# A change to a kernel

A Trainium2 kernel in Tile. Each change is traced through the code before it is run; then its result is given, and at the end why.

## The inputs

From the reference program:

~~~python
D_MODEL = 1024
BATCH = 1
SEQ = 1024
DEPTH = 2
DEC_BATCH = 8
DEC_SEQ = 1
PAST_LEN = 8192
PAGE_SIZE = 128
N_A_LAYERS = (DEPTH + 1) // 2
N_C_LAYERS = DEPTH // 2
A_HEADS = 4
A_DK = 128
A_DV = 128
A_KW = A_HEADS * A_DK
A_WIDTH = A_HEADS * A_DV
A_CHUNK = 32
B_WIDTH = D_MODEL - A_WIDTH
SC_WIDTH = 3
EVEN_SPLITS = (A_KW, 2 * A_KW, 2 * A_KW + A_WIDTH, 2 * A_KW + 2 * A_WIDTH,
               2 * A_KW + 2 * A_WIDTH + B_WIDTH, 2 * A_KW + 2 * A_WIDTH + 2 * B_WIDTH)
IN_EVEN = 2 * A_KW + 2 * A_WIDTH + 3 * B_WIDTH
M_INNER = 2 * D_MODEL
M_HEADDIM = 64
M_HEADS = M_INNER // M_HEADDIM
M_STATE = 128
M_GROUPS = 4
M_HPG = M_HEADS // M_GROUPS
M_CONV = 4
M_CHUNK = 64
M_GN = M_GROUPS * M_STATE
M_CONV_DIM = M_INNER + 2 * M_GN
IN_ODD = M_INNER + M_CONV_DIM + M_HEADS
D_FF = 4 * D_MODEL
EPS = 1e-6
kernel_name = 'hybrid_hgrn2_shortconv_ssd_step'
~~~

The reference program's inputs, by name, type and shape:

~~~text
x_prompt: float32 [1, 1024, 1024]
x_sample: float32 [8, 1, 1024]
c_prompt: float32 [1, 1024]
c_sample: float32 [8, 1024]
state_hgrn: float32 [1, 8, 4, 128, 128]
state_shortconv: float32 [1, 8, 2, 512]
state_ssm: float32 [1, 8, 32, 64, 128]
state_mconv: float32 [1, 8, 3, 3072]
ada_w: float32 [2, 1024, 6144]
ada_b: float32 [2, 6144]
norm_mix: float32 [2, 1024]
norm_mlp: float32 [2, 1024]
norm_final: float32 [1024]
w_in_even: float32 [1, 1024, 3584]
hgrn_lb: float32 [2, 512]
hgrn_gnorm: float32 [1, 128]
sc_w: float32 [1, 3, 512]
w_out_even: float32 [1, 1024, 1024]
w_in_odd: float32 [1, 1024, 5152]
mconv_w: float32 [1, 4, 3072]
mconv_b: float32 [1, 3072]
dt_bias: float32 [1, 32]
a_log: float32 [1, 32]
d_skip: float32 [1, 32]
m_norm: float32 [1, 2048]
w_out_odd: float32 [1, 2048, 1024]
mlp_w1: float32 [2, 1024, 4096]
mlp_w2: float32 [2, 4096, 1024]
~~~

## The kernel

This version passes the check below. Parts that the changes do not touch are left out, as marked.

~~~python
from contextlib import ExitStack
import concourse.bass as bass
import concourse.tile as tile
from concourse import mybir
from concourse._compat import with_exitstack
F32 = mybir.dt.float32
F32R = mybir.dt.float32r
BF16 = mybir.dt.bfloat16
I32 = mybir.dt.int32
AF = mybir.ActivationFunctionType
ALU = mybir.AluOpType
P = 128
D = 1024
KT = 8
T = 1024
NS = 8
TT = T + NS
EPS = 1e-6
NFF = 32
BLK = ((0, 256, 256), (256, 264, 256), (520, 512, 512), (0, 520, 512))
HALF = (0, 0, 1, 0)
HALF_BLKS = ((0, 1), (2,))
HALF_N = (520, 512)
OFF = (0, 256, 0, 0)
GRP = ((0,), (1,), (2,), (0, 1))
W2 = 524
N2, N3E, N3O, N3M = 8, 14, 6, 8
AHEAD = 3
RATE_A, RATE_B, RATE_E = 0.9, 0.7, 1.0
FLUSH = 1
_V = {}
# ... lines 32 to 36 left out
NV = _n
CM = {"ident": (0, 128), "cmask": (128, 128), "dmask": (256, 128), "sel": (384, 16)}
NCM = 400
def unit_order():
    o = []
    head = lambda h: 2 * [("e", h), ("e", 4 + h), ("e", 8 + h), ("e", 12 + h)]
    o += head(0) + head(1) + head(2) + [("eo", 0), ("eo", 1)] + head(3)
    o += [("e", 20), ("e", 24), ("e", 21), ("e", 25), ("eo", 2), ("eo", 3), ("e", 16), ("e", 17)]
    o += [("e", 22), ("e", 26), ("e", 23), ("e", 27), ("eo", 4), ("eo", 5), ("e", 18), ("e", 19), ("eo", 6), ("eo", 7)]
    for l in range(2):
        if l == 1:
            o += odd_order()
        for c in range(NFF // 4):
            o += [(f"w1{l}", 4 * c + j) for j in range(4)] + [(f"w2{l}", 4 * c + j) for j in range(4)]
    return o
def odd_order():
    bcx = lambda i: [("o", 32 + i % 4), ("o", 36 + i % 4)] + [("o", 16 + 4 * (i % 4) + m) for m in range(4)]
    z = lambda i: [("o", 4 * (i % 4) + m) for m in range(4)]
    out = lambda i: [("oo", 4 * (i % 4) + m) for m in range(4)]
    o = [("dt", 0)] + bcx(0)
    for i in range(8):
        if i == 3:
            o += z(3) + out(2) + [("dt", 0)] + bcx(4)
        else:
            o += (bcx(i + 1) if i < 7 else []) + z(i) + (out(i - 1) if i else [])
    return o + out(7)
HX = TT // 2
NPAIR = NFF // 2
LEAD, TAIL = 8, 2
PROD = (1, 6, 7, 5, 2, 4, 3)
ENDS = range(LEAD), range(NPAIR - TAIL, NPAIR)
SPLIT = {p for r in ENDS for p in r}
FRONT = [[(p, q) for p in r for q in (1, 2)] for r in ENDS]
BACK = lambda r, qs=PROD: [(p, q) for p in r for q in qs if p not in SPLIT or q not in (1, 2)]
AREST = (BACK(range(2, NPAIR - TAIL - 2)) + FRONT[1] + BACK(range(NPAIR - TAIL - 2, NPAIR - 1))
         + BACK((NPAIR - 1,), (6, 7, 4, 5, 3)))
AOPS = FRONT[0] + BACK((0, 1), (6, 7)) + BACK((0, 1), (5, 4, 3)) + AREST
APREP = (FRONT[0] + BACK((0,), (6, 7, 4, 3)) + BACK((1,), (6, 7)) + BACK((0, 1), (5,)) + BACK((1,), (4, 3)) + AREST)
APOS = {o: i for i, o in enumerate(APREP)}
def pair_tiles(p):
    return 8 * (p // 4) + p % 4, 8 * (p // 4) + p % 4 + 4
def work_order():
    o = []
    units = unit_order()
    for l in range(2):
        first = units.index((f"w1{l}", 0))
        o += units[:first] if l == 0 else odd_order()
        o += [(f"a{l}", j) for j in range(len(APREP) // 2)]
        for c in range(NFF // 4):
            o += [(f"w2{l}", 4 * c + j) for j in ((2, 3, 0, 1) if c == 0 else range(4))]
    return o
class Background:
    def __init__(self):
        self.gens = []
        self.width, self.rate, self.due = 2, 1.0, 0.0
    def add(self, g, first=False):
        self.gens.insert(0 if first else len(self.gens), g)
        return g
    def step(self, g):
        if next(g, self) is self:
            self.gens.remove(g)
    def tick(self, n=1):
        self.due += n * self.rate
        while self.due >= 1.0:
            self.due -= 1.0
            for g in self.gens[:self.width]:
                self.step(g)
    def drain(self, *which):
        for g in which:
            while g in self.gens:
                self.step(g if self.width == 1 else self.gens[0])
@with_exitstack
def kernel_body(ctx: ExitStack, tc: tile.TileContext, A: dict):
    nc = tc.nc
    V, S, PE = nc.vector, nc.scalar, nc.tensor
    cst = ctx.enter_context(tc.tile_pool(name="cst", bufs=1))
    big = ctx.enter_context(tc.tile_pool(name="big", bufs=1))
    wp = ctx.enter_context(tc.tile_pool(name="wp", bufs=1))
    tp = ctx.enter_context(tc.tile_pool(name="tp", bufs=1))
    dr = ctx.enter_context(tc.tile_pool(name="dr", bufs=1, space=bass.MemoryType.DRAM))
# ... lines 117 to 121 left out
    def phase(ectx, name, n3=0, extra_w=0, nff=2):
        ph.pool = ectx.enter_context(tc.tile_pool(name=name, bufs=1))
        ph.n3, ph.extra_w, ph.nw, ph.nff = n3, extra_w, 0, nff
    def psum(ectx, name, npg=4, npsm=4, npd=0):
        ph.ps = ectx.enter_context(tc.tile_pool(name="ps" + name, bufs=1, space=bass.MemoryType.PSUM))
        ph.npg, ph.npsm, ph.npd = npg, npsm, npd
    def t2(w=W2, dt=F32):
        t = tp.tile([P, W2], dt, name="t2", tag="t2", bufs=N2)
        return t[:, :w]
    def t3(w=W2, dt=F32):
        t = ph.pool.tile([P, W2], dt, name="t3", tag="t3", bufs=ph.n3)
        return t[:, :w]
    def sm(w):
        t = tp.tile([P, 64], F32, name="sm", tag="sm", bufs=6)
        return t[:, :w]
    def pd():
        return ph.ps.tile([P, 2, 512], F32, name="pd", tag="pd", bufs=ph.npd)
    def pg():
        if not ph.npg:
            return pd()[:, 0]
        return ph.ps.tile([P, 512], F32, name="pg", tag="pg", bufs=ph.npg)
    def psm():
        if not ph.npsm:
            return pd()[:, 0]
        return ph.ps.tile([P, 512], F32, name="psm", tag="psm", bufs=ph.npsm)
    def dma(out, in_):
        nc.sync.dma_start(out=out, in_=in_)
    def dma_aux(out, in_):
        tc.keep_in_program_order(nc.gpsimd.dma_start(out=out, in_=in_))
    bg = Background()
    cv = cst.tile([P, NV], F32, name="cv")
    cm = cst.tile([P, NCM], F32, name="cm")
    ct = cst.tile([P, KT, 32], F32, name="ct")
    dma(ct, A["cT"])
    dma(cv, A["cvec"])
    dma(cm, A["cmat"])
    def vec(name, i=0, w=1):
        o = _V[name][0]
        return cv[:, o + i:o + i + w]
# ... lines 161 to 164 left out
    ones = cst.tile([P, P], F32, name="ones")
    V.memset(ones, 1.0)
    scanm = cst.tile([P, 512], BF16, name="scanm")
    V.memset(scanm, 1.0)
    V.memset(scanm.rearrange("p (a t) -> p a t", t=64)[:, :, 0:1], 0.0)
    epst = cst.tile([P, 1], F32, name="epst")
    V.memset(epst, EPS)
    def new_x(dt=F32):
        return big.tile([P, KT, TT], dt, name="x", tag="x")
    x = new_x()
    table = [None]
    def act(out, in_, func, **kw):
        if func in (AF.Exp, AF.Ln):
            if table[0] != "le":
                tc.keep_in_program_order(S.preload_act_table_set("natural_log_exp_and_others"))
                table[0] = "le"
        elif func in (AF.Sigmoid, AF.Silu):
            table[0] = func
        S.activation(out, in_, func, **kw)
    mod = cst.tile([P, 96, 9], F32, name="mod")
    act(ct, ct, AF.Silu)
    def ada_gen(l, alloc, groups, depth=1):
        todo = []
        for g, ch in enumerate(groups):
            if len(ch) == 4:
                todo += [(g, [(c, k) for c in ch]) for k in range(KT)]
            else:
                todo += [(g, [(c, k + r) for c in ch for r in range(2)]) for k in range(0, KT, 2)]
        raws = []
        def load():
            if todo:
                g, parts = todo.pop(0)
                rs = [alloc(512) for _ in range(4)]
                for raw, (c, k) in zip(rs, parts):
                    dma(raw, A["ada"][12 * l + c][:, k * 512:k * 512 + 512])
                raws.append((g, rs, [k for _, k in parts]))
        for _ in range(depth):
            load()
        yield
        for g, ch in enumerate(groups):
            n = KT if len(ch) == 4 else KT // 2
            pt = psm()
            for i in range(n):
                gg, rs, ks = raws.pop(0)
                assert gg == g
                for j in (3, 0, 1, 2):
                    mm = PE.matmul(pt[32 * j:32 * j + 32], ct[:, ks[j]], rs[j], start=i == 0, stop=i == n - 1,
                                   tile_position=(0, 32 * j))
                    if j < 3 or pinned[0]:
                        tc.keep_in_program_order(mm)
                load()
                yield
            st = alloc(512)
            S.copy(st, pt)
            pm = psm()
            for q in range(4):
                mm = PE.transpose(pm[:, q * P:q * P + P], st[:, q * P:q * P + P], ident)
                if pinned[0]:
                    tc.keep_in_program_order(mm)
            d = 4 * (ch[1] - ch[0])
            i0 = 48 * l + 4 * ch[0]
            w = len(ch)
            to = lambda a: a.rearrange("p (j q) b -> p j q b", q=4)[:, ::d // 4]
            bias = vec("adab", i0, d * (w - 1) + 4).rearrange("p (j q) -> p j q", q=4)[:, ::d // 4].unsqueeze(3) \
                .broadcast_to([P, w, 4, 9])
            out = to(mod[:, i0:i0 + d * (w - 1) + 4, :])
            if w == 4:
                V.tensor_add(out, pm.rearrange("p (q j b) -> p j q b", q=4, j=4)[:, :, :, 0:9], bias)
            else:
                pv = pm.rearrange("p (q j r b) -> p r j q b", q=4, j=2, r=2)
                tmp = alloc(72).rearrange("p (j q b) -> p j q b", j=2, q=4)
                V.tensor_add(tmp, pv[:, 0, :, :, 0:9], bias)
                V.tensor_add(out, pv[:, 1, :, :, 0:9], tmp)
            yield
    ada, ada_rate = [iter(())], [1]
    pinned = [False]
    def ada_steps(n):
        for _ in range(n):
            next(ada[0], None)
    def mi(l, comp):
        return l * 48 + comp * 8
    def make_amod(l, comp, nname, a=None, ks=slice(0, KT)):
        if a is None:
            a = cst.tile([P, KT, 9], F32, name="am", tag="am", bufs=2)
        i, n = mi(l, comp) + ks.start, ks.stop - ks.start
        V.tensor_scalar(a[:, ks], mod[:, i:i + n, :], -0.5, -0.5, op0=ALU.mult, op1=ALU.add)
        V.tensor_mul(a[:, ks], a[:, ks], vec(nname, l * 8 + ks.start, n).unsqueeze(2).broadcast_to([P, n, 9]))
        return a
    order = work_order()
    WIDX = {}
    for u in unit_order():
        if u not in WIDX:
            WIDX[u] = len(WIDX)
    wpos = [0]
    units = []
    limit = [0]
    def load_unit(kind, idx):
        raw = wp.tile([P, 1024], F32, name="raw", tag="raw", bufs=2)
        dma(raw, A["W"][WIDX[(kind, idx)]])
        return raw
    asrc = {}
    def operand(l, p, q):
        key = (l, p)
        m1, m2 = pair_tiles(p)
        if key not in asrc:
            r = asrc[key] = {}
            w = load_unit(f"w1{l}", m1)
# ... lines 272 to 275 left out
            r[4] = a22
            r[5], r[6] = t3(512), t3(512)
            V.tensor_add(r[5], a21, a22)
            V.tensor_add(r[6], r[5], a11)
            r["a"] = a11, a12, a21, r[6]
        r = asrc[key]
        if q in (7, 3):
            a11, a12, a21, s2 = r["a"]
            r[q] = t3(512)
            V.tensor_add(r[q], *((a11, a21) if q == 7 else (a12, s2)))
        return r.pop(q)
    def prep(kind, idx, raw=None):
        pool, sfx, n = wp, "", 3
# ... lines 289 to 292 left out
        if (kind[:2], idx) == ("w2", NFF - 1):
            t = big.tile([P, 4160], F32R, name="wx", tag="hB", bufs=2)
            hi, lo = t[:, 0:1024], t[:, 1024:2048]
            raw = load_unit(kind, idx)
            S.copy(hi, raw)
            V.tensor_sub(lo, raw, hi.bitcast(F32))
            return hi, lo
        hi = pool.tile([P, 1024], F32R, name="whi", tag="whi" + sfx, bufs=n)
        lo = pool.tile([P, 1024], F32R, name="wlo", tag="wlo" + sfx, bufs=n)
        if kind[0] == "a":
            l, ops = int(kind[1]), APREP[2 * idx:2 * idx + 2]
            if ops in ([(p, 1), (p, 2)] for p in SPLIT):
                raw = load_unit(f"w1{l}", pair_tiles(ops[0][0])[0])
                S.copy(hi, raw)
                V.tensor_sub(lo, raw, hi.bitcast(F32))
                return hi, lo
            for i in range(2):
                src = operand(l, *ops[i])
                c = slice(512 * i, 512 * i + 512)
                S.copy(hi[:, c], src)
                V.tensor_sub(lo[:, c], src, hi[:, c].bitcast(F32))
            return hi, lo
        if raw is None:
            raw = load_unit(kind, idx)
        S.copy(hi, raw)
        V.tensor_sub(lo, raw, hi.bitcast(F32))
        return hi, lo
    def need(kind, idx):
        i = wpos[0]
        assert order[i] == (kind, idx), (i, order[i], kind, idx)
        wpos[0] += 1
        ada_steps(ada_rate[0])
        while len(units) <= min(i + AHEAD, max(i, limit[0] - 1)):
            units.append(prep(*order[len(units)]))
        u, units[i] = units[i], None
        return u
    def mm3(pt, trip, first=True, last=True):
        n = len(trip)
        for i, (wh, wl, xh, xl) in enumerate(trip):
            mm = PE.matmul(pt, wh, xh, start=first and i == 0, stop=False)
            if pinned[0]:
                tc.keep_in_program_order(mm)
            PE.matmul(pt, wh, xl, start=False, stop=False)
            PE.matmul(pt, wl, xh, start=False, stop=last and i == n - 1)
    def new_h(hf, tag=None):
        n = HALF_N[hf]
        tag = tag or ("hA", "hB")[hf]
        hh = big.tile([P, KT, n], F32R, name="hh", tag=tag, bufs=2, padded_shape=[P, KT, 520])
        hl = big.tile([P, KT, n], F32R, name="hl", tag=tag, bufs=2, padded_shape=[P, KT, 520])
        return hh, hl
    H = [None, None]
    hgen = {}
    def hsl(k, b):
        n, hf, o = BLK[b][1], HALF[b], OFF[b]
        return H[hf][0][:, k, o:o + n], H[hf][1][:, k, o:o + n]
    def h_trip(unit, b, ks=range(KT)):
        hi, lo = unit
        return [(hi[:, k * P:k * P + P], lo[:, k * P:k * P + P]) + hsl(k, b) for k in ks]
    def gemm_h(unit, b):
        pt = pg()[:, :BLK[b][1]]
        mm3(pt, h_trip(unit, b))
        return pt
    def rms(sq, n):
        out = []
        for o, w in ((0, n),) if n <= 512 else ((0, 256), (256, n - 256)):
            pt = psm()
            PE.matmul(pt[:, :w], ones, sq[:, o:o + w], start=True, stop=True)
            out.append((o, w, pt))
        return out
    def newton(pts, n, cnt, l=None):
        l = t2(n) if l is None else l
        v = t2(n)
        for o, w, pt in pts:
            act(l[:, o:o + w], pt[:, :w], AF.Ln, bias=epst, scale=1.0 / cnt)
            S.activation(v[:, o:o + w], pt[:, :w], AF.Identity, bias=epst, scale=1.0 / cnt)
        act(l, l, AF.Exp, scale=-0.5)
        q = t2(n)
        S.activation(q, l, AF.Square)
        V.tensor_mul(q, q, v)
        V.scalar_tensor_tensor(l, q, 3.0, l, op0=ALU.subtract, op1=ALU.mult)
        return l
    class Norm:
        def __init__(self, b):
            self.b, self.acc, self.prev = b, None, None
        def add(self, m):
            s, n, _ = BLK[self.b]
            if self.acc is None:
                self.acc = t2(n)
                S.activation(self.acc, x[:, m, s:s + n], AF.Square)
            else:
                q = t2(n)
                S.activation(q, x[:, m, s:s + n], AF.Square)
                V.tensor_add(self.acc, self.acc, q)
        def rstd(self, r=None):
            s, n, _ = BLK[self.b]
            return newton(rms(self.acc, n), n, D, r)
        def finish(self, am, shi):
            for _ in self.finish_gen(am, shi):
                pass
        def finish_gen(self, am, shi, r=None, k0=0, k1=KT):
            s, n, npr = BLK[self.b]
            if r is None:
                r = self.rstd()
            o = OFF[self.b]
            hh, hl = H[HALF[self.b]]
            def samples():
                nk = k1 - k0
                q = sm(nk * NS).rearrange("p (k b) -> p k b", b=NS)
                V.tensor_mul(q, x[:, k0:k1, 512:520], r[:, npr:n].unsqueeze(1).broadcast_to([P, nk, NS]))
                V.tensor_mul(q, q, am[:, k0:k1, 1:9])
                V.tensor_add(q, q, mod[:, shi + k0:shi + k1, 1:9])
                hs = hh[:, k0:k1, o + npr:o + n]
                S.copy(hs, q)
                V.tensor_sub(hl[:, k0:k1, o + npr:o + n], q, hs.bitcast(F32))
            for k in range(k0, k1):
                if k0 + 1 == k1 - 3 == k and npr < n:
                    samples()
                q = t2(npr)
                V.scalar_tensor_tensor(q, x[:, k, s:s + npr], am[:, k, 0:1], r[:, :npr], op0=ALU.mult, op1=ALU.mult)
                hs = hh[:, k, o:o + npr]
                S.activation(hs, q, AF.Identity, bias=mod[:, shi + k, 0:1])
                V.scalar_tensor_tensor(hl[:, k, o:o + npr], q, mod[:, shi + k, 0:1], hs.bitcast(F32),
                                       op0=ALU.add, op1=ALU.subtract)
                if k % 2:
                    yield
            if k1 - k0 == KT and npr < n:
                samples()
    class Resid:
        def __init__(self, gi):
            self.gi = gi
            self.acc = tp.tile([P, KT, NS], F32, name="racc", tag="racc", bufs=2)
            V.memset(self.acc, 0.0)
        def add(self, m, b, pt):
            s, n, npr = BLK[b]
            V.scalar_tensor_tensor(x[:, m, s:s + npr], pt[:, :npr], mod[:, self.gi + m, 0:1], x[:, m, s:s + npr],
                                   op0=ALU.mult, op1=ALU.add)
            if npr < n:
                V.tensor_add(self.acc[:, m, :], pt[:, npr:n], self.acc[:, m, :])
        def fin_sample(self, m):
            V.tensor_mul(self.acc[:, m, :], self.acc[:, m, :], mod[:, self.gi + m, 1:9])
            V.tensor_add(x[:, m, 512:520], x[:, m, 512:520], self.acc[:, m, :])
    def out_tile(ws, srcs, res, m, b):
        n = BLK[b][1]
        pt = pg()
        mm3(pt[:, :n], [w + s(b) for w, s in zip(ws, srcs)])
        res.add(m, b, pt[:, :n])
    def out_seq(ws, srcs, res):
        seq = [(m, b) for m in range(KT) for b in range(3)]
        seq[:6] = [(0, 0), (0, 1), (1, 0), (1, 1), (0, 2), (1, 2)]
        for i, (m, b) in enumerate(seq):
            out_tile(ws(m), srcs, res, m, b)
            if i % 2:
                bg.tick()
    def late(nm, gen):
        for m in range(KT):
            nm.add(m)
            if m % 2:
                yield
        for _ in range(4):
            yield
        yield from gen
    def out_last(ws, srcs, res, grps, last, lazy=()):
        for g in grps:
            nm = Norm(g) if last(g) else None
            for m in range(KT):
                for b in GRP[g]:
                    out_tile(ws(m), srcs, res, m, b)
                if 1 in GRP[g]:
                    res.fin_sample(m)
                if nm and g not in lazy:
                    nm.add(m)
                if g != 0 or m == 1:
                    bg.tick()
            if nm:
                gen = last(g)(nm)
                hgen[g] = bg.add(late(nm, gen) if g in lazy else gen)
    def rows(units):
        return lambda m: [(hi[:, m * P:m * P + P], lo[:, m * P:m * P + P]) for hi, lo in units]
    def quads(units):
        return lambda m: [(units[m // 2][0][:, c:c + P], units[m // 2][1][:, c:c + P])
                          for c in range(m % 2 * P, 1024, 256)]
    FW = 1040
    def new_ff():
        return (ph.pool.tile([P, FW], F32R, name="ffh", tag="ffh", bufs=ph.nff),
                ph.pool.tile([P, FW], F32R, name="ffl", tag="ffl", bufs=ph.nff))
    def ff_src(ff):
        return lambda b: (ff[0][:, BLK[b][0]:BLK[b][0] + BLK[b][1]], ff[1][:, BLK[b][0]:BLK[b][0] + BLK[b][1]])
    def split_to(hi, lo, src):
        S.copy(hi, src)
        V.tensor_sub(lo, src, hi.bitcast(F32))
    M = {}
    xd = dr.tile([P, KT, TT], F32, name="xd")
    def spill(b):
        s, n, _ = BLK[b]
        for k in range(0, KT, 2):
            dma_aux(xd[:, k:k + 2, s:s + n], x[:, k:k + 2, s:s + n])
    def mlp_norm(nm, am, shi, r=None):
        b = nm.b
        s, n, npr = BLK[b]
        if b == 3:
            M["B1"] = [big.tile([P, KT, HX], F32R, name="hh", tag="hA", bufs=2, padded_shape=[P, KT, 520])
                       for _ in range(2)]
        if r is None:
            r = nm.rstd()
            yield
        if npr < n:
            q = x[:, :, 512:520]
            V.tensor_mul(q, q, r[:, npr:n].unsqueeze(1).broadcast_to([P, KT, NS]))
            V.tensor_mul(q, q, am[:, :, 1:9])
            V.tensor_add(q, q, mod[:, shi:shi + 8, 1:9])
        for k in range(KT):
            q = x[:, k, s:s + npr]
            V.scalar_tensor_tensor(q, q, am[:, k, 0:1], r[:, :npr], op0=ALU.mult, op1=ALU.mult)
            S.activation(q, q, AF.Identity, bias=mod[:, shi + k, 0:1])
            if b == 3:
                split_to(M["B1"][0][:, k], M["B1"][1][:, k], x[:, k, 0:HX])
            if k % 2:
                yield
    def mlp_sums():
        hs = lambda k, i: x[:, k, i * HX:i * HX + HX]
        Q = [big.tile([P, KT, HX], F32R, name="hh", tag="hB", bufs=2, padded_shape=[P, KT, 520]) for _ in range(2)]
        R = [ph.pool.tile([P, KT, HX], F32R, name="hr", tag="hr", bufs=2, padded_shape=[P, KT, 520]) for _ in range(2)]
# ... lines 515 to 533 left out
    def mlp_more_sums():
        hs = lambda k, i: x[:, k, i * HX:i * HX + HX]
        h2 = lambda k, i: x[:, k:k + 2, i * HX:i * HX + HX]
        o2 = lambda t, k: (t[0][:, k:k + 2], t[1][:, k:k + 2])
        Q, R = M["Q"], M["R"]
# ... lines 539 to 544 left out
        for k in range(4):
            V.tensor_sub(ts[k], hs(k, 0), hs(4 + k, 0))
        yield
        X = M["X"] = new_x(F32R)
# ... lines 549 to 553 left out
    def mlp(l, res, last, lorder=(3, 2), more=None):
        nonlocal x
        bg.width = 1
        fd = [dr.tile([P, 2, TT], F32R, name="fd", tag=f"fd{i}") for i in range(NFF)]
# ... lines 558 to 560 left out
        def ff_out(m, half, src, sign):
# ... lines 562 to 564 left out
            if stage[0] is None:
                hi, lo = t2(HX, F32R), t2(HX, F32R)
                split_to(hi, lo, r)
                for i, a in enumerate((hi, lo)):
                    dma_aux(fd[m][:, i, half * HX:half * HX + HX], a)
            else:
# ... lines 571 to 575 left out
        def product(w, q, pt):
            o, (hi, lo) = w
            for hb in range(2):
                c = slice(hb * HX // 2, (hb + 1) * HX // 2)
                mm3(pt[:, hb, 0:HX // 2], [(hi[:, o + k * P:o + k * P + P], lo[:, o + k * P:o + k * P + P],
                                            M[q][k][0][:, c], M[q][k][1][:, c]) for k in range(4)])
        def load_ff(c):
            pool, tag = ((big, "hA"), (ph.pool, "hr"), (big, "hB"), (ph.pool, "hr"), (big, "hB"), (ph.pool, "hr"),
                         (big, "hA"), (ph.pool, "hr"))[c]
            ffs = [pool.tile([P, 4, FW], F32R, name="ffc", tag=tag, bufs=2) for _ in range(2)]
            yield ffs
            for j in range(4):
                for i in range(2):
                    dma_aux(ffs[i][:, j, 0:TT], fd[4 * c + j][:, i])
                    yield
        def kept(p):
            if p in SPLIT and p not in saved:
                saved[p] = t3(HX)
                dma_aux(saved[p], keep[p])
        got, ffs = [], None
        for i, (p, q) in enumerate(AOPS):
# ... lines 597 to 624 left out
            if q == 1:
                U[p, 1] = t2(HX)
                S.copy(v2(U[p, 1]), pv)
                if p in SPLIT:
                    keep[p] = dr.tile([P, HX], F32, name="kept", tag=f"kept{p}")
# ... lines 630 to 662 left out
        NCH = NFF // 4
# ... lines 664 to 682 left out
    lbt = cst.tile([P, 4], F32, name="lbt")
    lbo = cst.tile([P, 4], F32, name="lbo")
    def hgrn_consts():
        e = sm(8)
        mx = sm(4)
        V.tensor_max(mx, vec("lb", 0, 4), vec("lb", 4, 4))
        V.tensor_sub(e[:, 0:4], vec("lb", 0, 4), mx)
        V.tensor_sub(e[:, 4:8], vec("lb", 4, 4), mx)
        act(e, e, AF.Exp)
        V.tensor_add(mx, e[:, 0:4], e[:, 4:8])
        V.reciprocal(mx, mx)
        V.tensor_mul(lbt, e[:, 4:8], mx)
        V.tensor_scalar(lbo, lbt, -1.0, 1.0, op0=ALU.mult, op1=ALU.add)
    gnh = cst.tile([P, 1], F32, name="gnh")
    scs = cst.tile([P, 4, NS, 2], F32, name="scs")
    scp_o = cst.tile([P, 4, 2], F32, name="scp_o")
    def unit_gemm(unit, blks, evac):
        for b in blks:
            pt = gemm_h(unit, b)
            evac(b, OFF[b], BLK[b][1], pt)
            bg.tick(BLK[b][2] // 256)
    def hgrn_gen(h, hf, st, carry, ff):
# ... lines 705 to 707 left out
        if hf == 0:
            stt = ph.pool.tile([P, NS * P], F32, name="hst", tag="hst", bufs=1)
# ... lines 710 to 719 left out
        B = f[:, :512]
        V.tensor_tensor_scan(B, scanm, B, 0.0, op0=ALU.mult, op1=ALU.add)
# ... lines 722 to 775 left out
        if hf == 0:
            vd = dr.tile([NS, P], F32, name="vd", tag="vd", bufs=2)
# ... lines 778 to 842 left out
        V.scalar_tensor_tensor(r, r, gnh, g, op0=ALU.mult, op1=ALU.mult)
# ... lines 844 to 854 left out
                def ev(b, o, n, pt):
                    d = st["new" + name][:, o:o + n]
                    if func is None:
                        S.copy(d, pt)
                    else:
                        act(d, pt, func)
                    if name == "g":
                        V.tensor_mul(d, d, pt)
                    if b != 0:
                        st[name] = st.pop("new" + name)
                return ev
            def run(name, kind_idx, func):
                u = need(*kind_idx)
                unit_gemm(u, HALF_BLKS[hf], evac(name, func))
# ... lines 869 to 872 left out
                def part(i, ks):
                    for k in ks:
                        for b, pt in pts[i]:
                            mm3(pt, h_trip(us[i], b, (k,)), k == 0, k == KT - 1)
# ... lines 877 to 910 left out
        def ev_c(b, o, n, pt):
            S.copy(cgs[HALF[b]][:, o:o + n], pt)
# ... lines 913 to 941 left out
    def conv_gate(outs, ff):
        def ev(b, o, n, pt):
            s = BLK[b][0]
            c = outs[HALF[b]][:, o:o + n]
            V.tensor_mul(c, pt, c)
            split_to(ff[0][:, s:s + n], ff[1][:, s:s + n], c)
        return ev
    def even_mixer(res, last, rest):
# ... lines 950 to 964 left out
        turn = [0]
        def alloc(w):
            turn[0] += 1
            return t2(w) if turn[0] % 2 else t3(w)
        ada[0] = ada_gen(0, alloc, ((6, 7, 8, 9), (10, 11)))
# ... lines 970 to 987 left out
    na = cst.tile([P, 1], F32, name="na")
# ... lines 989 to 991 left out
    def dtile(w=136):
        t = ph.pool.tile([P, 136], F32, name="dtr", tag="dtr", bufs=4)
        return t[:, :w]
    def odd_dt(hf, o):
        u = need("dt", 0)
        nt = 128 if hf else 136
        raw = dtile(nt)
        hs3 = ph.pool.tile([P, 4, P], F32, name="hs3", tag="hs3", bufs=2)
        def ev(b, oo, n, pt):
            r0 = OFF[b] // P
            for rr in range(BLK[b][2] // P):
                r = r0 + rr
                S.activation(raw[32 * r:32 * r + 32, 0:P], pt[32 * r:32 * r + 32, rr * P:rr * P + P], AF.Identity,
                             bias=vec("dtb")[32 * r:32 * r + 32])
            if b == 1:
                S.activation(raw[:, P:nt], pt[:, 256:264], AF.Identity, bias=vec("dtb"))
# ... lines 1008 to 1011 left out
        V.tensor_scalar(q, e, 2.0, None, op0=ALU.add)
# ... lines 1013 to 1018 left out
        V.scalar_tensor_tensor(q, q, 1.0, z, op0=ALU.add, op1=ALU.mult)
        V.tensor_scalar(q, q, 2.0, None, op0=ALU.mult)
        dtt = z
        V.scalar_tensor_tensor(dtt, raw, 0.0, q, op0=ALU.max, op1=ALU.add)
        da = e
        V.tensor_scalar(da, dtt, na, None, op0=ALU.mult)
        cs = raw
        V.tensor_tensor_scan(cs[:, 0:P], ones, da[:, 0:P], 0.0, op0=ALU.mult, op1=ALU.add)
        csd = dr.tile([P, P], F32, name="csd", tag="csd", bufs=2)
# ... lines 1028 to 1030 left out
        esd = dr.tile([P, P], F32, name="esd", tag="esd", bufs=2)
        dma(esd, ecs)
        cdd = dr.tile([P, 1], F32, name="cdd", tag="cdd", bufs=2)
# ... lines 1034 to 1039 left out
        if hf == 0:
            sd = dr.tile([2, 32, NS], F32, name="sd")
# ... lines 1042 to 1045 left out
            o.dts = ph.pool.tile([P, 2, 16, NS], F32, name="dts")
# ... lines 1047 to 1050 left out
        def rest():
            yield
            yield
            pt = psm()
            PE.transpose(pt[:, 0:P], dtt[:, 0:P], ident)
            PE.transpose(pt[:, P:2 * P], cs[:, 0:P], ident)
            PE.transpose(pt[:, 2 * P:3 * P], dl, ident)
            o.nat = hs3[:, 0:3]
            V.tensor_copy(o.nat.rearrange("p a t -> p (a t)"), pt[:, 0:3 * P])
# ... lines 1060 to 1062 left out
        raw = t3(n + 3)
        acc = dst
        w = lambda tap: vec("mcw", tap * 24 + t)
        bias = vec("mcb", t)
# ... lines 1067 to 1070 left out
        def ev(b, o, nb, pt):
            S.copy(raw[:, 3 + o:3 + o + nb], pt)
            S.activation(acc[:, o:o + nb], pt, AF.Identity, bias=bias, scale=w(3))
            if b == 0:
                return
            for tap in (2, 1, 0):
                V.scalar_tensor_tensor(acc[:, 0:512], raw[:, tap:tap + 512], w(tap), acc[:, 0:512],
                                       op0=ALU.mult, op1=ALU.add)
                if b == 1:
                    V.scalar_tensor_tensor(acc[:, 512:520], mst[:, tap, t, :], w(tap), acc[:, 512:520],
                                           op0=ALU.mult, op1=ALU.add)
# ... lines 1082 to 1085 left out
    def odd_bcx(hf, g, o, before):
        par = 4 * (g % 2)
        n = HALF_N[hf]
        dst = [o.bcz[:, par, 0:n], o.bcz[:, par + 1, 0:n]] + [o.xy[:, par + m, 0:n] for m in range(4)]
        ts = [16 + g, 20 + g] + [4 * g + m for m in range(4)]
        for i in range(6):
            if i == 2:
                before()
            odd_conv(hf, ts[i], need("o", 16 + ts[i]), dst[i])
            silus.append(dst[i])
    silus = []
    def flush_silus():
        for d in silus:
            act(d, d, AF.Silu)
        silus.clear()
    def odd_ssd(hf, g, o):
# ... lines 1102 to 1108 left out
        def load(r):
            hs = 32 * r + 8 * g
            Rs = []
            for q in range(2):
                R = t2(512)
                dma(R, o.csd[hs + 4 * q:hs + 4 * q + 4].rearrange("(o h) t -> o (h t)", o=1).broadcast_to([P, 512]))
                Rs.append(R)
            return Rs
        def load_e(r):
            hs = 32 * r + 8 * g
            if hf == 0 and r == 0:
                return None
            E = t2(512)
            for hh in range(2):
                ev = o.esd[hs:hs + 8].rearrange("(m h) t -> h m t", h=2)[hh:hh + 1]
                dma(E[64 * hh:64 * hh + 64].rearrange("p (m t) -> p m t", t=P), ev.broadcast_to([64, 4, P]))
            return E
# ... lines 1126 to 1139 left out
        for r in range(4):
# ... lines 1141 to 1159 left out
            E = load_e(r)
# ... lines 1161 to 1192 left out
    def alternate(*gs):
        gs = list(gs)
        while gs:
            for g in list(gs):
                if next(g, None_) is None_:
                    gs.remove(g)
                else:
                    yield
    None_ = object()
    def odd_sample(g, o):
        par = 4 * (g % 2)
        ds = []
        for i in range(2):
            d = dr.tile([NS, P], F32, name="bcd", tag="bcd", bufs=4)
# ... lines 1207 to 1210 left out
        dx = tp.tile([P, 4, 16], F32, name="dx", tag="dx", bufs=2)
# ... lines 1212 to 1237 left out
    def odd_z(hf, g, o):
        par = 4 * (g % 2)
        n = HALF_N[hf]
        for m in range(4):
            z = o.bcz[:, (2, 3, 6, 7)[m], 0:n]
            def ev(b, oo, nb, pt):
                S.copy(z[:, oo:oo + nb], pt)
            unit_gemm(need("o", 4 * g + m), HALF_BLKS[hf], ev)
            silus.append(z)
    def odd_norm(hf, g, o, srcs, spare=False):
        par = 4 * (g % 2)
        n = HALF_N[hf]
# ... lines 1250 to 1265 left out
        if spare:
            fs = [(t3(512, F32R), t2(512, F32R)) for _ in range(4)]
        else:
            fh = [new_ff(), new_ff()]
# ... lines 1270 to 1278 left out
            def src(b, f=f, f0=f0):
                oo = OFF[b]
                nb = BLK[b][1]
                return f[0][:, f0 + oo:f0 + oo + nb], f[1][:, f0 + oo:f0 + oo + nb]
# ... lines 1283 to 1285 left out
    def odd_mixer(res, norm_half, last):
        nonlocal halo, mst, mxs
        halo = ph.pool.tile([P, 24, 3], F32, name="halo")
        mst = ph.pool.tile([P, 3, 24, NS], F32, name="mst")
        mxs = ph.pool.tile([P, 24, NS], F32, name="mxs")
# ... lines 1291 to 1294 left out
        o.mn = cst.tile([P, 16], F32, name="mn")
        V.tensor_scalar(o.mn, vec("mnorm", 0, 16), -0.5, None, op0=ALU.mult)
        Sp = ph.pool.tile([P, 4, 512], F32, name="ssd_state")
        o.S = [Sp[:, g] for g in range(4)]
        o.xy = big.tile([P, 8, 520], F32, name="xy", tag="hB", bufs=2)
        o.bcz = big.tile([P, 8, 520], F32, name="bcz", tag="hB", bufs=2)
# ... lines 1301 to 1309 left out
            def before():
                if i >= 2:
                    norm(i - 2)
                    bg.drain(ng[i - 2])
# ... lines 1314 to 1318 left out
        def z(i):
            if i >= 1:
                norm(i - 1)
            odd_z(i // 4, i % 4, oh[i // 4])
        def norm(i, spare=False):
            if ng[i] is None:
                bg.drain(ssd[i])
                flush_silus()
                ng[i] = bg.add(odd_norm(i // 4, i % 4, oh[i // 4], srcs[i], spare), True)
                bg.step(ng[i])
                bg.step(ng[i])
# ... lines 1330 to 1351 left out
        for i in range(8):
            if i == 3:
                z(3)
                hb = bg.add(norm_half[0][1](), True)
                out(2)
                bg.drain(hb)
# ... lines 1358 to 1360 left out
            if i == 5:
                bg.add(norm_half[1][0](), True)
            if i < 7:
                bcx(i + 1)
            z(i)
            if i == 7:
                norm(7, True)
                bg.add(norm_half[1][1]())
                bg.rate = RATE_E
# ... lines 1370 to 1378 left out
    def upto(name):
        ends = {"even": [k for k, u in enumerate(order) if u[0] == "eo"][-1] + 1,
                "mlp0": [k for k, u in enumerate(order) if u[0] == "w20"][-1] + 1,
                "odd": [k for k, u in enumerate(order) if u[0] == "oo"][-1] + 1, "mlp1": len(order)}
        limit[0] = ends[name]
    state = {}
    with ExitStack() as e:
        phase(e, "even", n3=N3E)
        psum(e, "even")
        upto("even")
        def load_x(g):
            c = slice(BLK[g][0], BLK[g][0] + BLK[g][1])
            for q in range(2):
                dma(x[:, 4 * q:4 * q + 4, c], A["xT"][:, 4 * q:4 * q + 4, c])
        load_x(3)
        ada[0] = ada_gen(0, t3, ((0, 2), (1, 3)), 3)
        ada_steps(2)
        raws = [wp.tile([P, 1024], F32, name="raw", tag="raw", bufs=2) for _ in range(2)]
        raws.append(ph.pool.tile([P, NS * P], F32, name="hst", tag="hst", bufs=1))
        first = [(wp.tile([P, 1024], F32R, name="whi", tag="whi", bufs=3),
                  wp.tile([P, 1024], F32R, name="wlo", tag="wlo", bufs=3)) for _ in range(3)]
        def halves(c):
            for u in range(3):
                dma(raws[u][:, c], A["W"][WIDX[order[u]]][:, c])
        def split(c):
            for (hi, lo), raw in zip(first, raws):
                tc.keep_in_program_order(S.copy(hi[:, c], raw[:, c]))
                V.tensor_sub(lo[:, c], raw[:, c], hi[:, c].bitcast(F32))
        halves(slice(0, 512))
        nm = Norm(3)
        for m in range(KT):
            nm.add(m)
        ada_steps(1)
        r = nm.rstd()
        ada_steps(2)
        split(slice(0, 512))
        ada_steps(1)
        units.extend(first)
        H[0], H[1] = new_h(0), new_h(1)
        am = make_amod(0, 1, "nmix", ks=slice(0, 4))
        for _ in nm.finish_gen(am, mi(0, 0), r, 0, 4):
            pass
        def rest():
            halves(slice(512, 1024))
            for _ in range(4):
                ada_steps(1)
                yield
            split(slice(512, 1024))
            ada_steps(1)
            make_amod(0, 1, "nmix", am, slice(4, 8))
            for _ in nm.finish_gen(am, mi(0, 0), r, 4, 8):
                pass
            load_x(2)
            raw = load_unit(*order[3])
            ada_steps(99)
            ada[0] = ada_gen(0, t3, ((4, 5),), 3)
            ada_steps(1)
            yield raw
        def second():
            nm = Norm(2)
            for m in range(KT):
                nm.add(m)
                if m % 2:
                    yield
            yield from nm.finish_gen(am, mi(0, 0))
        hgen[2] = bg.add(second())
        def to_mlp0(b):
            def gen(nm):
                if b == 3:
                    state["am"] = make_amod(0, 4, "nmlp")
                spill(b)
                yield from mlp_norm(nm, state["am"], mi(0, 3))
            return gen
        even_mixer(Resid(mi(0, 2)), to_mlp0, rest)
    def to_odd(b):
        def gen(nm):
            state["am1"] = make_amod(1, 1, "nmix")
            H[0] = new_h(0)
            yield from nm.finish_gen(state["am1"], mi(1, 0))
        return gen if b == 3 else None
    with ExitStack() as e:
        phase(e, "mlp0", n3=N3M)
        psum(e, "mlp0", 0, 0, 4)
        upto("mlp0")
        turn = [0]
        def alloc(w):
            turn[0] += 1
            return t2(w) if turn[0] % 2 else t3(w)
        mlp(0, Resid(mi(0, 5)), to_odd, more=lambda: ada_gen(1, alloc, ((0, 1, 2, 3), (4, 5, 6, 7), (8, 9, 10, 11))))
        bg.drain(*bg.gens)
    def half_norm(b, hf, tag, amod, comp):
        r = []
        def sums():
            if state.get(amod) is None:
                state[amod] = make_amod(1, 4, "nmlp")
            nm = Norm(b)
            for m in range(KT):
                nm.add(m)
                if m % 2:
                    yield
            r.append(nm)
            r.append(nm.rstd(ph.pool.tile([P, W2], F32, name="rh", tag="rh", bufs=1)[:, :BLK[b][1]]))
        def finish():
            if comp:
                spill(b)
                yield
                yield from mlp_norm(r[0], state[amod], mi(1, comp), r[1])
            else:
                H[hf] = new_h(hf, tag)
                yield from r[0].finish_gen(state[amod], mi(1, comp), r[1])
        return sums, finish
    def to_mlp1(nm):
        spill(2)
        hgen[2] = bg.add(mlp_norm(nm, state["am2"], mi(1, 3)))
    with ExitStack() as e:
        phase(e, "odd", n3=N3O)
        psum(e, "odd")
# ... lines 1496 to 1498 left out
    nf = cst.tile([P, KT], F32, name="nf")
    V.tensor_scalar(nf, vec("nfin", 0, 8), -0.5, None, op0=ALU.mult)
    def to_out(nm):
        s, n, _ = BLK[nm.b]
        r = nm.rstd()
        yield
        for m in range(KT):
            y = x[:, m, s:s + n]
            V.scalar_tensor_tensor(y, y, nf[:, m:m + 1], r, op0=ALU.mult, op1=ALU.mult)
            if m % 2:
                dma(A["o_y"][m - 1:m + 1, :, s:s + n].rearrange("m p t -> p m t"), x[:, m - 1:m + 1, s:s + n])
                yield
    with ExitStack() as e:
        phase(e, "mlp1", n3=N3M)
        psum(e, "mlp1", 0, 0, 4)
# ... lines 1514 to 1516 left out
_OUTS = {"o_y": (KT, P, TT), "o_hgp": (4, P, P), "o_hgs": (4, P, NS * P), "o_scp": (P, 4, 2), "o_scs": (P, 4, NS, 2),
         "o_ssp": (4, P, 512), "o_sss": (16, P, NS * P), "o_mcp": (P, 24, 3), "o_mcs": (P, 3, 24, NS)}
def pack(inputs):
    import numpy as np
    I = {k: np.asarray(v) for k, v in inputs.items()}
    f = np.ascontiguousarray
# ... lines 1523 to 1529 left out
    aw = I["ada_w"]
    out["ada"] = f(aw.reshape(2, KT, P, 12, 512).transpose(0, 3, 2, 1, 4).reshape(24, P, KT * 512))
    ch = lambda a: a.reshape(-1, P).T
    cols = {"adab": ch(I["ada_b"]), "nmix": ch(I["norm_mix"]), "nmlp": ch(I["norm_mlp"]), "nfin": ch(I["norm_final"]),
            "lb": ch(I["hgrn_lb"]), "gn": ch(I["hgrn_gnorm"]), "scw": ch(I["sc_w"]), "mcw": ch(I["mconv_w"]),
            "mcb": ch(I["mconv_b"]), "mnorm": ch(I["m_norm"]), "dtb": np.tile(I["dt_bias"][0], 4)[:, None],
            "alog": np.tile(I["a_log"][0], 4)[:, None],
# ... lines 1537 to 1549 left out
    dtw = np.tile(wo[:, 5120:5152], (1, 4))
# ... lines 1551 to 1558 left out
    W = np.empty((len(seen), P, 1024), np.float32)
# ... lines 1560 to 1567 left out
def unpack(r):
    import numpy as np
    f = np.ascontiguousarray
    y = r["o_y"].reshape(D, TT).T
# ... lines 1572 to 1581 left out
def kernel(**inputs):
    import concourse.bacc as _bacc
    import concourse.tile as _tile
    from concourse import mybir as _mybir
    from concourse.bass_utils import run_bass_kernel_spmd as _run
    arrays = pack(inputs)
    nc = _bacc.Bacc("TRN2", target_bir_lowering=False, num_devices=1)
    aps = {}
    for name, a in arrays.items():
        aps[name] = nc.dram_tensor(name, a.shape, _mybir.dt.from_np(a.dtype), kind="ExternalInput").ap()
    for name, shape in _OUTS.items():
        aps[name] = nc.dram_tensor(name, shape, _mybir.dt.float32, kind="ExternalOutput").ap()
# ... lines 1594 to 1598 left out
~~~

## The check

Each version is built for the chip and then run in the instruction-level simulator with its race detector on. The run must end, and the outputs must be finite and agree with the reference within bounds. A version can fail by a data race, a semaphore race, a deadlock, NaN or inf, wrong values, a read of memory that it has not written, or a refusal by the build. The simulator fills memory that was never written with NaN and refuses most reads of bytes that still belong to an earlier tile. Tile gives a tile its slot at its first write; tiles of one tag take their slots in the order in which the code first writes them, while other ready work may be reordered; a deadlock over slots is found when the kernel is built.

## Change 1, to the kernel above

~~~diff
--- before.py
+++ after.py
@@ -1,4 +1,5 @@
 from contextlib import ExitStack
+from itertools import chain
 import concourse.bass as bass
 import concourse.tile as tile
 from concourse import mybir
@@ -183,7 +184,7 @@
         S.activation(out, in_, func, **kw)
     mod = cst.tile([P, 96, 9], F32, name="mod")
     act(ct, ct, AF.Silu)
-    def ada_gen(l, alloc, groups, depth=1):
+    def ada_gen(l, alloc, groups, depth=1, alloc2=None):
         todo = []
         for g, ch in enumerate(groups):
             if len(ch) == 4:
@@ -214,7 +215,7 @@
                         tc.keep_in_program_order(mm)
                 load()
                 yield
-            st = alloc(512)
+            st = (alloc2 or alloc)(512)
             S.copy(st, pt)
             pm = psm()
             for q in range(4):
@@ -232,7 +233,7 @@
                 V.tensor_add(out, pm.rearrange("p (q j b) -> p j q b", q=4, j=4)[:, :, :, 0:9], bias)
             else:
                 pv = pm.rearrange("p (q j r b) -> p r j q b", q=4, j=2, r=2)
-                tmp = alloc(72).rearrange("p (j q b) -> p j q b", j=2, q=4)
+                tmp = (alloc2 or alloc)(72).rearrange("p (j q b) -> p j q b", j=2, q=4)
                 V.tensor_add(tmp, pv[:, 0, :, :, 0:9], bias)
                 V.tensor_add(out, pv[:, 1, :, :, 0:9], tmp)
             yield
@@ -410,9 +411,10 @@
                 q = t2(npr)
                 V.scalar_tensor_tensor(q, x[:, k, s:s + npr], am[:, k, 0:1], r[:, :npr], op0=ALU.mult, op1=ALU.mult)
                 hs = hh[:, k, o:o + npr]
-                S.activation(hs, q, AF.Identity, bias=mod[:, shi + k, 0:1])
-                V.scalar_tensor_tensor(hl[:, k, o:o + npr], q, mod[:, shi + k, 0:1], hs.bitcast(F32),
-                                       op0=ALU.add, op1=ALU.subtract)
+                i1 = S.activation(hs, q, AF.Identity, bias=mod[:, shi + k, 0:1])
+                i2 = V.scalar_tensor_tensor(hl[:, k, o:o + npr], q, mod[:, shi + k, 0:1], hs.bitcast(F32),
+                                            op0=ALU.add, op1=ALU.subtract)
+                self.done = i1, i2
                 if k % 2:
                     yield
             if k1 - k0 == KT and npr < n:
@@ -1391,7 +1393,13 @@
             for q in range(2):
                 dma(x[:, 4 * q:4 * q + 4, c], A["xT"][:, 4 * q:4 * q + 4, c])
         load_x(3)
-        ada[0] = ada_gen(0, t3, ((0, 2), (1, 3)), 3)
+        slots = []
+        def alloc0(w):
+            if not slots:
+                t = big.tile([P, 4160], F32, name="t", tag="hB", bufs=2)
+                slots.extend(t[:, 512 * i:512 * i + 512] for i in range(8))
+            return slots.pop(0)
+        ada[0] = chain(ada_gen(0, alloc0, ((0, 2),), 4, t3), ada_gen(0, t3, ((1, 3),), 3))
         ada_steps(2)
         raws = [wp.tile([P, 1024], F32, name="raw", tag="raw", bufs=2) for _ in range(2)]
         raws.append(ph.pool.tile([P, NS * P], F32, name="hst", tag="hst", bufs=1))
@@ -1402,7 +1410,7 @@
                 dma(raws[u][:, c], A["W"][WIDX[order[u]]][:, c])
         def split(c):
             for (hi, lo), raw in zip(first, raws):
-                tc.keep_in_program_order(S.copy(hi[:, c], raw[:, c]))
+                S.copy(hi[:, c], raw[:, c])
                 V.tensor_sub(lo[:, c], raw[:, c], hi[:, c].bitcast(F32))
         halves(slice(0, 512))
         nm = Norm(3)
@@ -1414,7 +1422,7 @@
         split(slice(0, 512))
         ada_steps(1)
         units.extend(first)
-        H[0], H[1] = new_h(0), new_h(1)
+        H[0] = new_h(0)
         am = make_amod(0, 1, "nmix", ks=slice(0, 4))
         for _ in nm.finish_gen(am, mi(0, 0), r, 0, 4):
             pass
@@ -1423,8 +1431,11 @@
             for _ in range(4):
                 ada_steps(1)
                 yield
-            split(slice(512, 1024))
+            act_done, dve_done = nm.done
+            with tc.issue_after(act_done.ins), tc.issue_after(dve_done.ins):
+                split(slice(512, 1024))
             ada_steps(1)
+            H[1] = new_h(1)
             make_amod(0, 1, "nmix", am, slice(4, 8))
             for _ in nm.finish_gen(am, mi(0, 0), r, 4, 8):
                 pass
~~~

### Trace

1. The diff, in its order.
 - Imports `chain`.
 - `ada_gen` gains `alloc2`, used for `st` (512) and `tmp` (72). The callers left alone pass none.
 - `finish_gen` stores its last ScalarE and VectorE instructions in `self.done`.
 - The first `ada[0]` becomes a chain of two generators. The first, ((0,2),), has depth 4, raws from `alloc0` (tag hB) and `alloc2=t3`. The second, ((1,3),), has depth 3 with t3.
 - `split` loses `keep_in_program_order` on its copies.
 - `H[1] = new_h(1)` (tag hB) moves into `rest()`.
 - The second `split` runs inside two `issue_after` blocks.

2. Shapes of `alloc0`. Each tile is [P, 4160] F32, 16640 bytes per partition, and its last slice ends at 4096. The other hB tiles are 8 x 520 x 4 = 16640 bytes, so the tag does not grow. A two-chunk group has `todo` at k = 0, 2, 4, 6, which is 4 entries of 4 raws, or 16 raws. Two tiles of 8 slices hold exactly these. The `load()` calls after depth 4 find `todo` empty. The third hB tile is then `hh` of `new_h(1)`. No space problem.

3. Could the hB slots deadlock? Both `t` tiles are read only by the first generator's matmuls. `H[1]` is first written by block 2's `finish_gen`, traced later. Those matmuls depend on `ct` and the DMAs, not on `H[1]`. `finish_gen` for block 3 uses `HALF[3] = 0`, so only `H[0]`. No cycle.

4. Could `second()` unpack `H[1]` while it is None? It reads `x` of block 2 first, and that block is loaded by `load_x(2)` in `rest()`, after `H[1] = new_h(1)`. The driver is left out, but any order that gives `nm.add` loaded data also has `H[1]` set. Closed.

5. t3 slots, `n3=14`. The first generator now takes only `st` and `tmp`. The second takes 12 raws at its start, then 4 more after its first matmuls, then `st` and `tmp`. The reuse is in the order of the reads, and the matmuls free the old raws. This does not hold a slot against itself.

6. `split` without pinning: each copy writes `hi`, and the subtract reads it through a bitcast of the same tile, so the tracked dependency remains. With `issue_after`, the ScalarE copies follow the last activation of the first four k, and the VectorE subtracts follow its last VectorE instruction. Both are earlier in the trace and need nothing from the second half of `first`. `nm.done` is set by the call with k 0 to 4, before `rest()`. Closed.

7. Yield counts of `ada_gen`, because a chain restarts the generator's prologue. One generator has one `yield` after its first loads, then per two-chunk group n = KT // 2 = 4 yields for the matmuls and one after the write to `mod`.
 - Before: 1 + 5 + 5 = 11.
 - After: (1 + 5) + (1 + 5) = 12.
 So the chain has one more step. Is there a step to spare?

8. Steps by hand before `even_mixer`. `ada_steps(2)`: #1 loads, #2 i = 0. `ada_steps(1)`: #3 i = 1. `ada_steps(2)`: #4 i = 2, #5 i = 3. `ada_steps(1)`: #6 transposes and adds into `mod`. Chunks 0 and 2 give `mod` columns 0..3 and 8..11. `make_amod` with ks 0:4 reads `mi(0,1)` = 8..11, and `finish_gen` with k 0 to 4 reads the shift 0..3. All are written. This half is right in both versions.

9. Steps in `rest()`. Old code: four `ada_steps(1)` were #7 to #10, i = 0..3 of group (1,3). The `ada_steps(1)` after `split` was #11, the write to `mod`. That fits exactly. New code: #7 ends the first generator and enters the second, which only loads 12 raws and yields. #8, #9 and #10 are i = 0, 1, 2. #11 after `split` is i = 3, which closes the PSUM accumulation and yields. The transposes and `V.tensor_add(out, ...)` are in #12.

10. What follows #11 in program order? `H[1] = new_h(1)`, then `make_amod(0, 1, "nmix", am, slice(4, 8))`. That starts with `V.tensor_scalar(a[:, ks], mod[:, i:i + n, :], ...)`, i = 8 + 4 = 12, n = 4, columns 12..15. Their writer is chunk 3's tail, #12. The `finish_gen` over k 4 to 8 also reads `mod` columns 4..7 (chunk 1) as bias and in `samples()`. #12 runs only in `ada_steps(99)`, after `load_x(2)` and `load_unit`. Nothing earlier printed writes these columns: `mod` is one `cst` tile with no memset.

11. Could Tile turn the order round? Dependencies are tracked in the traced order, so the later add becomes a write after the read; it is not a producer for it. The read sees bytes that no instruction has filled.

12. Could a left-out line give the missing step? `need` calls `ada_steps(ada_rate[0])`, and the part of `even_mixer` and `head` that drives `rest()` is not printed. Against an earlier `need`: `units` holds three entries, so `need` at i = 0 with the limit of "even" would itself prepare `order[3]`, while `rest()` loads that unit by hand and yields its raw. The old count also fits the printed calls with none spare. A hidden step remains possible but is not shown.

13. Remaining places: the PE transposes still come from `psm()` tiles, and the ada operands stay F32 with the same tile positions. The new tag use is legal for DMA and TensorE.

14. Weighing: slots, `issue_after` and the moved `H[1]` close. The chain's extra prologue yield leaves `mod` columns 4..7 and 12..15 unwritten at their first read, on every schedule, given the printed step calls. The forecast is a read of never-written memory in the second `make_amod`. The same bytes would show as NaN if the simulator reported only the value.

Verdict before the run: it reads memory that it has not written, or goes out of bounds (chance of passing: 13 in 100).

### Result

The version read memory that it had not written, or went out of bounds.

~~~text
RuntimeError: Attempt to read data for sbuf tensor mod_83 (id: 13) accessed memory that's uninitialized
~~~

## Trying a fix

Steps 7, 9 and 10 found it: `mod_83` (id 13) is the tile `mod`, uninitialized in columns 12 to 15 when the second `make_amod` reads them. The chain needs 12 steps, and 11 precede that read. Stepping the second generator's prologue before `rest()` restores the old cadence.

~~~diff
--- before.py
+++ after.py
@@ -1421,5 +1421,5 @@
         ada_steps(2)
         split(slice(0, 512))
-        ada_steps(1)
+        ada_steps(2)
         units.extend(first)
         H[0] = new_h(0)
~~~

Step 6 writes columns 0 to 3 and 8 to 11, step 7 only loads. The four steps in `rest()` are then i = 0 to 3, and the one after `split` writes columns 4 to 7 and 12 to 15 before `make_amod`. In t3, `st`, `tmp` and 12 raws make 14, the tag's count, and the next four raws wait only for finished readers. The moved `H[1]` and `issue_after` could still hide a second fault, but the failing version was built with them. Chance of passing: 88 in 100.

The patched version passed the check.

The run confirms that one more step before `rest()` puts the write to `mod` ahead of its reader; the patched version was not run on a chip. This cures the fault without a new ordering call, and the chain, the hB operands and the `issue_after` blocks all stay. The 12 raws are requested before the second `halves`. `ada_steps(2)` after the second `split` would also supply the missing step.

## Why change 1 failed

The writer must be traced before the reader. Tile makes a read wait only for writes that come before it in the trace. The message names only `mod`; the columns and the reader come from the count of steps. Before the change one generator, with a single prologue, fitted the printed calls exactly. A chip would give wrong results too, since the code would scale and shift half the channels with leftover bytes; this was not run.

The trace in hindsight. Steps 7 to 10 decided it, with the right cause, and their counts hold. Step 13 is loosely worded: the PE transposes read `st`, in SBUF, and write to a `psm()` tile; nothing turned on it. Step 12 left open a hidden step in the left-out lines of `even_mixer` and `head`; the failing run settles that none supplied the write before the first read. The patched version keeps the hB `alloc0`, the `issue_after` blocks, the unpinned copies and the moved `H[1]`, so its pass supports steps 2 to 6 in the simulator. No second fault showed.

To carry over. When a generator advanced by fixed step counts is split or chained, recount every `yield`, prologue included, against the calls made before the first read of what it writes.
